# A change to a kernel

A Trainium2 kernel in Tile. Each change is traced through the code before it is run; then its result is given, and at the end why.

## The inputs

From the reference program:

~~~python
D_MODEL = 1024
BATCH = 1
SEQ = 1024
DEPTH = 2
N_MIXERS = 4
DN_ALPHA = (2.0 * DEPTH) ** 0.25
DN_BETA = (8.0 * DEPTH) ** -0.25
LN_EPS = 1e-5
GDN_HEADS = 8
GDN_DK = D_MODEL // GDN_HEADS
GDN_DV = D_MODEL // GDN_HEADS
GDN_CONV = 4
GDN_CHUNK = 64
RET_HEADS = 4
RET_DK = D_MODEL // RET_HEADS
RET_DV = 2 * D_MODEL // RET_HEADS
RET_CHUNK = 128
RET_ROPE_BASE = 10000.0
GMLP_CHUNK = 128
GMLP_WIDTH = 2 * D_MODEL
GMLP_GROUPS = 8
SB_HEADS = 16
SB_DH = D_MODEL // SB_HEADS
SB_BLOCK = 128
FFN_HIDDEN = ((8 * D_MODEL // 3 + 255) // 256) * 256
FFN_CONV = 3
kernel_name = 'hybrid_interleaved_gdn_ret_gmlp_sb_trunk'
F32 = jnp.float32
_drawn_inputs = setup_inputs
def setup_inputs(seed: int = 0) -> dict:
    key = jax.random.key(seed)
    ks = jax.random.split(key, 32)
    D, F = D_MODEL, FFN_HIDDEN
    def nrm(i, shape, scale):
        return jax.random.normal(ks[i], shape, F32) * scale
    gdn_qkv = 2 * GDN_HEADS * GDN_DK + GDN_HEADS * GDN_DV
    gdn_in = gdn_qkv + GDN_HEADS * GDN_DV + 2 * GDN_HEADS
    ret_in = 2 * RET_HEADS * RET_DK + 2 * RET_HEADS * RET_DV
    a_vals = jax.random.uniform(ks[14], (GDN_HEADS,), F32, 1.0, 16.0)
    dt = jnp.exp(jax.random.uniform(ks[15], (GDN_HEADS,), F32, math.log(1e-3), math.log(1e-1)))
    return {
        'x': nrm(0, (BATCH, SEQ, D), 1.0),
        'c': nrm(1, (BATCH, D), 1.0),
        'cond_w': nrm(2, (D, D), D ** -0.5),
        'cond_b': nrm(3, (D,), 0.01),
        'ada_w': nrm(4, (DEPTH, D, 6 * D), 0.1 * D ** -0.5),
        'ada_b': nrm(5, (DEPTH, 6 * D), 0.01),
        'ln_g': 1.0 + nrm(6, (DEPTH, 2, D), 0.02),
        'ln_b': nrm(7, (DEPTH, 2, D), 0.02),
        'ffn_up': nrm(8, (DEPTH, D, 2 * F), D ** -0.5),
        'ffn_conv_w': nrm(9, (DEPTH, FFN_CONV, F), FFN_CONV ** -0.5),
        'ffn_conv_b': nrm(10, (DEPTH, F), 0.01),
        'ffn_down': nrm(11, (DEPTH, F, D), DN_BETA * F ** -0.5),
        'gdn_w_in': nrm(12, (D, gdn_in), D ** -0.5),
        'gdn_conv_w': nrm(13, (GDN_CONV, gdn_qkv), GDN_CONV ** -0.5),
        'gdn_a_log': jnp.log(a_vals),
        'gdn_dt_bias': dt + jnp.log(-jnp.expm1(-dt)),
        'gdn_norm_w': 1.0 + nrm(16, (GDN_DV,), 0.02),
        'gdn_w_out': nrm(17, (GDN_HEADS * GDN_DV, D), DN_BETA * (GDN_HEADS * GDN_DV) ** -0.5),
        'ret_w_in': nrm(18, (D, ret_in), D ** -0.5),
        'ret_w_out': nrm(19, (RET_HEADS * RET_DV, D), DN_BETA * (RET_HEADS * RET_DV) ** -0.5),
        'gmlp_w_in': nrm(20, (D, 2 * GMLP_WIDTH), D ** -0.5),
        'gmlp_ln_g': 1.0 + nrm(21, (GMLP_WIDTH,), 0.02),
        'gmlp_ln_b': nrm(22, (GMLP_WIDTH,), 0.02),
        'gmlp_w_s': nrm(23, (GMLP_GROUPS, GMLP_CHUNK, GMLP_CHUNK), GMLP_CHUNK ** -0.5),
        'gmlp_b_s': 1.0 + nrm(24, (GMLP_GROUPS, GMLP_CHUNK), 0.01),
        'gmlp_w_out': nrm(25, (GMLP_WIDTH, D), DN_BETA * GMLP_WIDTH ** -0.5),
        'sb_w_in': nrm(26, (D, 3 * D), D ** -0.5),
        'sb_w_out': nrm(27, (D, D), DN_BETA * D ** -0.5),
    }
def setup_inputs(seed=0):
    import zlib
    import numpy as np
    out = dict(_drawn_inputs(seed))
    spreads = {}
    factors = {'cond_b': 32.393, 'ada_b': 4.77, 'ffn_conv_b': 8.0, 'gdn_norm_w': 22.961}
    for name, (base, spread) in spreads.items():
        noise = np.random.default_rng([zlib.crc32(name.encode()), seed]).standard_normal(out[name].shape)
        drawn = base * np.exp(spread * noise) if base else spread * noise
        out[name] = __import__('jax').numpy.asarray(drawn.astype(out[name].dtype))
    for name, factor in factors.items():
        out[name] = (out[name] * factor).astype(out[name].dtype)
    return out
~~~

## The kernel

This version passes the check below. Parts that the changes do not touch are left out, as marked.

~~~python
import math
from contextlib import ExitStack, nullcontext
import numpy as np
import concourse.bass as bass
from concourse import mybir
from concourse._compat import with_exitstack
F32 = mybir.dt.float32
F32R = mybir.dt.float32r
AF = mybir.ActivationFunctionType
ALU = mybir.AluOpType
AX = mybir.AxisListType
P = 128
D = 1024
S = 1024
KT = D // P
HALF = 512
NCH = S // P
GH = 8
RH = 4
F = 2816
NF = F // P
HP = 3000
ABLK = ("11", "12", "22", "S1", "S2", "S3", "S4")
ALPHA = 4.0 ** 0.25
BAL = {"r11": 0, "r12": 0, "r22": 0, "rS1": 0, "rS2": 0, "rS3": 0, "rS4": 0, "rw21": 0, "rwT1": 0, "rwT2": 0, "rwT3": 0, "rwT4": 0, "rn": 0, "rh": 1, "011": 0, "012": 0, "022": 0, "0S1": 0, "0S2": 0, "0S3": 0, "0S4": 0, "0w21": 0, "0wT1": 0, "0wT2": 0, "0wT3": 0, "0wT4": 0, "0n": 1, "0h": 0, "f11": 0, "f12": 0, "f22": 0, "fS1": 0, "fS2": 0, "fS3": 0, "fS4": 0, "fw21": 0, "fwT1": 0, "fwT2": 0, "fwT3": 0, "fwT4": 0, "fn": 1, "fh": 0, "gw": 0, "gh": 0, "gn": 3, "b1": 0, "b2": 0, "b3": 0, "b4": 0, "bT": 0, "ba": 0, "rw11": 0, "rw22": 0, "0w11": 0, "0w22": 0, "fw11": 0, "fw22": 0}
LN_EPS = 1e-5
@with_exitstack
def trunk_kernel(ctx: ExitStack, tc, A):
    nc = tc.nc
    pe, act, dve, pool, sp = nc.tensor, nc.scalar, nc.vector, nc.gpsimd, nc.sync
    cp = ctx.enter_context(tc.tile_pool(name="cp", bufs=1))
    sb = ctx.enter_context(tc.tile_pool(name="sb", bufs=1))
    ps = ctx.enter_context(tc.tile_pool(name="ps", bufs=4, space=bass.MemoryType.PSUM))
    dr = ctx.enter_context(tc.tile_pool(name="dr", bufs=1, space=bass.MemoryType.DRAM))
    BUFS = {"hTa": 8, "hTb": 8, "qkv": 24, "aux": 4, "auh": 8, "lane": 4, "cv": 4, "ada": 1,
            "wr": 2, "wh": 2, "wl": 2, "t2": 3, "sm": 14, "sm2": 6, "st": 8, "s8": 6, "S": 4, "qx": 3, "fs": 1, "xT": 2}
    def tl(tag, shape, dt=F32, name=None):
        return sb.tile(shape, dt, tag=tag, name=name or tag, bufs=BUFS[tag])
    def two(tag, dt=F32, name=None):
        if tag in ("qkv", "auh"):
            return tl(tag, [P, HALF], dt, name), tl(tag, [P, HALF], dt, name)
        t = tl(tag, [P, 2, HALF], dt, name)
        return t[:, 0], t[:, 1]
    def ct(name, shape, dt=F32):
        return cp.tile(shape, dt, tag=name, name=name)
    def acc_tile():
        return ps.tile([P, HALF], F32, tag="acc", name="acc", bufs=4)
    def mm_tile():
        return ps.tile([P, HALF], F32, tag="mm", name="mm", bufs=2)
    def sc_tile():
        return ps.tile([P, HALF], F32, tag="sc", name="sc", bufs=2)
    def acc4():
        return [acc_tile(), acc_tile(), acc_tile(), acc_tile()]
    def bc(ap, n):
        return ap.unsqueeze(2).to_broadcast([ap.shape[0], ap.shape[1], n])
    def bm(ap, n):
        return ap.unsqueeze(1).to_broadcast([ap.shape[0], n, ap.shape[1]])
    def v4(ap):
        return ap.rearrange("p (c f) -> p c f", f=P)
    def flat(ap):
        return ap.rearrange("p a b -> p (a b)")
    def hs(half):
        return slice(half * HALF, (half + 1) * HALF)
    xs = [dr.tile([S, D], F32, tag=f"xs{i}", name=f"xs{i}") for i in range(3)]
    oTd = [dr.tile([GH, P, S], F32, tag="oTd0", name="oTd0")]
    def split(dst_h, dst_l, src, eng=dve):
        act.activation(dst_h, src, AF.Copy)
        eng.tensor_tensor(dst_l, src, dst_h, ALU.subtract)
    anchor = {}
    def after(key):
        return tc.issue_after(anchor[key].ins) if key in anchor else nullcontext()
    def kn(ap):
        return ap.rearrange("p (k n) -> p k n", n=P)
    def load_w(src, tags=("wh", "wl"), raw="wr", eng=dve):
        wr = tl(raw, [P, D])
        anchor["w"] = sp.dma_start(wr, src)
        wh = tl(tags[0], [P, D], F32R, name="wh")
        wl = tl(tags[1], [P, D], F32R, name="wl")
        split(wh, wl, wr, eng)
        return kn(wh), kn(wl)
    def mm3(acc, w, k, hl, first, last, mm=pe.matmul):
        wh, wl = w
        mm(acc, wl[:, k], hl[0], start=first, stop=False)
        mm(acc, wh[:, k], hl[1], start=False, stop=False)
        mm(acc, wh[:, k], hl[0], start=False, stop=last)
    bg = []
    bg_ps = [None]
    bg_tag = ["xT"]
    def bg_step(tile=mm_tile):
        bg_ps[0] = tile
        if bg:
            bg.pop(0)()
    def gemm_feat(src, hT_, step=True):
        w = load_w(src)
        accs = [acc_tile() for _ in hT_]
        for a, ht in zip(accs, hT_):
            for k in range(KT):
                mm3(a, w, k, ht[k], k == 0, k == KT - 1)
        if step:
            bg_step(acc_tile)
        return accs
# ... lines 102 to 115 left out
    def col_sum(a, tile=None):
        pt = (tile or mm_tile)()
        for j in range(4 * len(a)):
            pe.matmul(pt[:, j:j + 1], a[j // 4][:, j % 4 * P:j % 4 * P + P], ones[:, 0:1], start=True, stop=True)
        return pt
    def by_cols(banks, w, v, k):
        for j, bank in enumerate(banks):
            pe.matmul(bank[:, 0:1], w[:, j * P:(j + 1) * P], v[:, k:k + 1], start=(k == 0), stop=(k == KT - 1))
# ... lines 124 to 138 left out
    ident, m_incl, m_low = [cst[:, i * P:(i + 1) * P] for i in range(3)]
    def vcol(name):
        a, n = VC[name]
        return vc[:, a:a + n]
# ... lines 143 to 151 left out
    def bias_cols(i, j):
        return ada_b[:, i * 48 + j * 8:i * 48 + j * 8 + 8]
    def row_load(src, key=None, eng=sp, tag="auh"):
        t = two(tag, F32, "rowb")
        with after(key):
            for hf in range(2):
                eng.dma_start(t[hf], src[:, hs(hf)].to_broadcast([P, HALF]))
        return t
# ... lines 160 to 207 left out
    def fold(i, which, ln_idx):
        sh, sc = vecs[i, 3 * which], vecs[i, 1 + 3 * which]
        g = ln_gc[:, ln_idx * 8:ln_idx * 8 + 8]
        b = ln_bc[:, ln_idx * 8:ln_idx * 8 + 8]
        scale = ct(f"fs{i}{which}", [P, KT])
        shift = ct(f"fh{i}{which}", [P, KT])
        dve.tensor_mul(scale, sc, g)
        dve.tensor_mul(shift, sc, b)
        dve.tensor_add(shift, shift, sh)
        return scale, shift
    def build_one(tag, xts, scale, shift, f, eng=dve):
        pt = mm_tile()
        for t in range(4):
            pe.transpose(pt[:, t * P:(t + 1) * P], xts[t][:, f * P:(f + 1) * P], ident)
        tmp = tl("t2", [P, HALF])
        act.activation(tmp, pt, AF.Identity, bias=shift[:, f:f + 1], scale=scale[:, f:f + 1])
        ht = two(tag, F32R, "hT")
        split(ht[0], ht[1], tmp, eng)
        return ht
    def build_hT(tag, xts, scale, shift, fr=range(KT)):
        return [build_one(tag, xts, scale, shift, f) for f in fr]
    def load_row(src, half, t, key=None, tag="lane"):
        xt = tl(tag, [P, D], name="xt")
        r0 = half * HALF + t * P
        with after(key), after("w" if key is None else None):
            sp.dma_start(xt, src[r0:r0 + P, :])
        return xt
    def mma(acc, t, a, w, first, last, mm):
        sl = slice(t * P, (t + 1) * P)
        mm(acc, a[1][:, sl], w[0], start=first, stop=False)
        mm(acc, a[0][:, sl], w[1], start=False, stop=False)
        mm(acc, a[0][:, sl], w[0], start=False, stop=last)
    def add_row(st, col, xv, c):
        dve.scalar_tensor_tensor(xv, xv, ALPHA, c, ALU.mult, ALU.add, accum_out=st[:, col:col + 1])
    def row_stats(st, xt):
        dve.tensor_tensor(st[:, 2:3], st[:, 0:1], st[:, 1:2], ALU.add)
        dve.tensor_scalar(st[:, 2:3], st[:, 2:3], -1.0 / D, None, ALU.mult)
        for h2 in range(2):
            act.activation(sc_tile(), xt[:, hs(h2)], AF.Square, bias=st[:, 2:3], accum_out=st[:, 4 + h2:5 + h2])
        dve.tensor_tensor(st[:, 4:5], st[:, 4:5], st[:, 5:6], ALU.add)
        dve.tensor_scalar(st[:, 4:5], st[:, 4:5], 1.0 / D, LN_EPS, ALU.mult, ALU.add)
        pool.tensor_tensor(st[:, 3:4], st[:, 4:5], mhalf[:, 0:1], ALU.pow)
    def row_bn(st, xt, mv):
        dve.bn_aggr(mv[:, 0:2], st)
        dve.tensor_scalar(mv[:, 2:3], mv[:, 1:2], LN_EPS, None, ALU.add)
        pool.tensor_tensor(mv[:, 3:4], mv[:, 2:3], mhalf[:, 0:1], ALU.pow)
    def normalize(xt, st, on_act):
        if on_act:
            dve.tensor_tensor(st[:, 2:3], st[:, 2:3], st[:, 3:4], ALU.mult)
            act.activation(xt, xt, AF.Identity, bias=st[:, 2:3], scale=st[:, 3:4])
        else:
            dve.tensor_scalar(xt, xt, st[:, 2:3], st[:, 3:4], ALU.add, ALU.mult)
    def proj_ln(half, nk, get_hl, wsrc, xsrc, G, key=None, final=None, hooks=(), per=2, tag="lane", done=None):
        hooks = list(hooks)
        xts = []
# ... lines 263 to 267 left out
        stats = [tl("st", [P, 2, 6]) for _ in range(4)]
        def mmt(acc, t, hl, w, kk, first, last):
            sl = slice(t * P, (t + 1) * P)
            wh, wl = w
            ns = slice(kk * 4, kk * 4 + 4)
            pe.matmul(acc, hl[1][:, sl], wh[:, ns], start=first, stop=False)
            pe.matmul(acc, hl[0][:, sl], wl[:, ns], start=False, stop=False)
            pe.matmul(acc, hl[0][:, sl], wh[:, ns], start=False, stop=last)
        for nh in range(2):
# ... lines 277 to 297 left out
            for t in range(4):
                for n, (hl, w, kk) in enumerate(tail):
                    mmt(accs[t], t, hl, w, kk, False, n == 3)
                tmp = tl("t2", [P, HALF])
                dve.tensor_mul(tmp, accs[t], G[nh])
# ... lines 303 to 305 left out
                if nh == 1:
                    mv = tl("s8", [P, 4], name="mv")
                    row_bn(stats[t], xts[t], mv)
                    dve.tensor_scalar(xts[t], xts[t], mv[:, 0:1], mv[:, 3:4], ALU.subtract, ALU.mult)
        if done:
            for k in range(nk - 4, nk):
# ... lines 312 to 314 left out
        return xts
    def ln_store(half, t, xts, dst, key):
        r0 = half * HALF + t * P
        anchor[key] = act.dma_start(dst[r0:r0 + P, :], xts[t])
    def gain_rows(n, key, tag="auh"):
        return [row_load(A[nm][n:n + 1, :], key, sp, tag) for nm in ("ln_g", "ln_b")]
    xg = [dr.tile([S, D], F32, tag=f"xg{i}", name=f"xg{i}") for i in range(3)]
    def ln_hooks(half, xts, tag, vecs2, out, dst, key, npool=0):
        def build(f):
            out.append(build_one(tag, xts, *vecs2(), f, pool if f < npool else dve))
        return ([lambda f=f: build(f) for f in range(KT)]
                + [lambda t=t: ln_store(half, t, xts, dst, key) for t in range(4)])
    def build_T(B, xts, scale, shift, tags):
        tags = dict(zip(("T1", "T2", "T3", "T4", "22"), tags))
        tags["12"] = tags["T1"]
        for nm in tags:
            B[nm] = [None] * 4
        def put(nm, k, src, eng=dve):
            t = two(tags[nm], F32R, nm)
            split(t[0], t[1], src, eng)
            B[nm][k] = t
        def load(f, tag):
            pt = mm_tile()
            for t in range(4):
                pe.transpose(pt[:, t * P:(t + 1) * P], xts[t][:, f * P:(f + 1) * P], ident)
            tmp = tl(tag, [P, HALF], name="bt")
            act.activation(tmp, pt, AF.Identity, bias=shift[:, f:f + 1], scale=scale[:, f:f + 1])
            return tmp
        def joined(hl):
            pt = mm_tile()
            for n, t in enumerate(hl):
                pe.matmul(pt, ident_r, t, start=n == 0, stop=n == 1)
            return pt
        raw = []
        for k, tg in enumerate((("qkv", "qkv"), ("qkv", "qkv"), ("t2", "t2"), ("t2", "ada"))):
            b12, b22 = load(k, tg[0]), load(4 + k, tg[1])
            put("12", k, b12)
            put("22", k, b22)
            raw.append((b12, b22))
        def rest():
            for k in range(4):
                t1, b22 = raw[k]
                x11 = joined(B["11"][k])
                dve.tensor_sub(b22, b22, t1)
                put("T3", k, b22)
                dve.tensor_add(b22, b22, x11)
                put("T2", k, b22)
                dve.tensor_sub(t1, t1, x11)
                put("T1", k, t1)
                dve.tensor_sub(b22, joined(B["21"][k]), b22)
                put("T4", k, b22)
        return rest
    xin = A["x"]
    gdn_cw = vcol("gdn_conv")
    norm_w = vcol("norm_w")
    def conv_half(tile_idx, acc, half, o, prev):
        raw = tl("cv", [P, 516], name="raw")
        if half == 0:
            pool.memset(raw[:, 0:3], 0.0)
        else:
            pool.tensor_copy(raw[:, 0:3], prev[:, HALF:HALF + 3])
        act.activation(raw[:, 3:515], acc, AF.Copy)
        w = gdn_cw[:, tile_idx * 4:tile_idx * 4 + 4]
        oh = o[half]
        act.activation(oh, acc, AF.Copy, scale=w[:, 3:4])
        for j in range(1, 4):
            dve.scalar_tensor_tensor(oh, raw[:, 3 - j:515 - j], w[:, 3 - j:4 - j], oh, ALU.mult, ALU.add)
# ... lines 382 to 405 left out
    first = [None, GH, GH + 1, GH + 2]
# ... lines 407 to 409 left out
    def load_first(n):
        ti = first[n]
        src = A["gdn_wab"] if ti is None else A["gdn_wqkv"][ti]
        ws.append(load_w(src, ("wh", "wl") if n < 2 else ("aux", "aux"), "hTa"))
    def mod_loads(g):
        w = mw[g] = [tl("hTb" if g < 2 else "qkv", [P, HALF] if g > 1 else [P, 2, HALF], name="mvw") for _ in range(4 if g < 2 else 8)]
        for j, t in enumerate(w):
            sp.dma_start(t, A["ada0"][g][:, 2 * j:2 * j + 2] if g < 2 else A["ada0"][g][:, j])
    def mod_cols(g):
        w = mw[g]
        n = 2 * P if g == 0 else HALF
        a = tl("t2", [P, HALF], name="mva")[:, 0:n]
        bank = [sc_tile(), sc_tile()] if g == 0 else None
        for k in range(KT):
            wk = w[k // 2][:, k % 2] if g < 2 else w[k]
            if k == 0:
                dve.tensor_scalar(a, wk[:, 0:n], e[:, 0:1], None, ALU.mult)
            else:
                dve.scalar_tensor_tensor(a, wk[:, 0:n], e[:, k:k + 1], a, ALU.mult, ALU.add)
            if g == 0:
                by_cols(bank, wk[:, n:], e, k)
        pt = mm_tile()
        for j in range(n // P):
            pe.matmul(pt[:, j:j + 1], a[:, j * P:(j + 1) * P], ones[:, 0:1], start=True, stop=True)
        c = slice(2 * g, 2 * g + 2)
        dve.scalar_tensor_tensor(sc1[:, c], pt[:, 0:2], 1.0, bias_cols(0, 1)[:, c], ALU.add, ALU.add)
        if g == 0:
            for j in range(2):
                dve.tensor_add(sh1[:, j:j + 1], bank[j][:, 0:1], bias_cols(0, 0)[:, j:j + 1])
        else:
            dve.tensor_add(sh1[:, c], pt[:, 2:4], bias_cols(0, 0)[:, c])
    xT = {}
    def turn(half, f):
        pt = mm_tile()
        for t in range(4):
            pe.transpose(pt[:, t * P:(t + 1) * P], xt[half][t][f // 4][:, f % 4 * P:(f % 4 + 1) * P], ident)
        return pt
    def hold(half, fs):
        for f in fs:
            if half == 0 and f > 3:
                if f % 2 == 0:
                    xT["w"] = tl("wr", [P, 2, HALF], name="xT")
                t = xT["w"][:, f % 2]
            else:
                t = tl("auh" if half else "xT", [P, HALF], name="xT")
            act.activation(t, turn(half, f), AF.Copy)
            xT[half, f] = t
    def first_k(half, f):
        src = xT[half, f] if (half, f) in xT else turn(half, f)
        tmp = tl("t2", [P, HALF])
        act.activation(tmp, src, AF.Identity, bias=sh1[:, f:f + 1], scale=sc1[:, f:f + 1])
        ht = two(("hTa", "hTb")[half], F32R, "hT")
        split(ht[0], ht[1], tmp)
        hT[half].append(ht)
        if accs[half] is None:
            accs[half] = [sc_tile(), sc_tile()] if half else acc4()
        for n, acc in enumerate(accs[half]):
            mm3(acc, ws[n], f, ht, f == 0, f == KT - 1)
    xt = [[tl("lane", [P, 2, HALF], name="xt") for _ in range(4)], [[None, None] for _ in range(4)]]
    xt[0] = [(t[:, 0], t[:, 1]) for t in xt[0]]
    def load_x(half, c):
        for t in range(4):
            if half:
                xt[1][t][c] = tl("auh", [P, HALF], name="xt")
            r0 = half * HALF + t * P
            sp.dma_start(xt[half][t][c], xin[r0:r0 + P, hs(c)])
    mod_loads(0)
    load_x(0, 0)
    load_first(0)
    mod_cols(0)
    hold(0, range(2, 4))
    for n in range(1, 4):
        load_first(n)
    mod_loads(1)
    load_x(0, 1)
    first_k(0, 0)
    first_k(0, 1)
    mod_cols(1)
    hold(0, range(4, 8))
    mod_loads(2)
    load_x(1, 0)
    first_k(0, 2)
    first_k(0, 3)
    mod_cols(2)
    hold(1, range(4))
    mod_loads(3)
    load_x(1, 1)
    first_k(0, 4)
    first_k(0, 5)
    mod_cols(3)
    for f in range(4):
        first_k(1, f)
    first_k(0, 6)
    first_k(0, 7)
    for f in range(4, 8):
        first_k(1, f)
    abh = []
    prevs = {}
    def first_out(n, half, acc):
        ti = first[n]
        if ti is None:
            t = tl("cv", [P, 516], name="ab")
            act.activation(t[:, 0:HALF], acc, AF.Copy)
            abh.append(t)
            return
        if half == 0:
            feats[ti] = two("qkv", F32, "qkv")
        prevs[ti] = conv_half(ti, acc, half, feats[ti], prevs.get(ti))
    for half in range(2):
        for n, acc in enumerate(accs[half]):
            first_out(n, half, acc)
    m_lowr = ct("m_lowr", [P, P], F32R)
    act.activation(m_lowr, m_low, AF.Copy)
    ident_r = ct("ident_r", [P, P], F32R)
    act.activation(ident_r, ident, AF.Copy)
    def c64(name, dt=F32):
        return ct(name, [P, NCH, GH], dt)
    U, DT, R, St = {}, {}, {}, {}
    cj, ir = {}, {}
    RTX = {}
    clk = [0.0]
    pin = [None]
    events = {}
    def pq(inst, cost):
        if pin[0] is not None:
            tc.add_manual_dep(inst.ins, pin[0].name,
                              mybir.DependencyInfo(mybir.DependencyClass.NoSync, mybir.DependencyReason.DATA),
                              reason="issue order")
        pin[0] = inst.ins
        clk[0] += cost
    def pm(out, lhsT, rhs, start=True, stop=True, cost=0.216, **kw):
        pq(pe.matmul(out, lhsT, rhs, start=start, stop=stop, **kw), cost)
    def ptr(out, src):
        pq(pe.transpose(out, src, ident), 0.109)
    def after_ev(*names):
        return ("ev", names)
    def emit(name, lat=0.0):
        events[name] = clk[0] + lat
    def run(todo):
        pin[0] = None
# ... lines 550 to 582 left out
    def fx(ti, n):
        return feats[ti][n // 4][:, n % 4 * P:(n % 4 + 1) * P]
    def q4s(q4):
        return slice(q4 * 4, (q4 + 1) * 4)
    free = {"qkv": BUFS["qkv"] - 2 * (len(first) - 1), "lane": 4, "aux": 4, "auh": 8, "t2": 3}
    def take(tag, n):
        while free[tag] < n:
            yield lambda: free[tag] >= n
        free[tag] -= n
    def give(tag, n):
        free[tag] += n
# ... lines 594 to 624 left out
    Ld = dr.tile([GH, P, S], F32, tag="Ld", name="Ld")
    mneg = ct("mneg", [P, P])
    dve.tensor_scalar(mneg, m_incl, 1e30, -1e30, ALU.mult, ALU.add)
    def decay(h):
        for q4 in range(2):
            yield from take("t2", 2)
            gm = [tl("t2", [P, 4, P], F32R, name="gm") for _ in range(2)]
            for t, g in zip(gm, (gh64, gl64)):
                pool.tensor_tensor(t, bm(m_incl, 4), bc(g[:, q4s(q4), h], P), ALU.mult)
            yield LAT["gm"]
            pt = mm_tile()
            pm(pt, m_lowr, gm[1], start=True, stop=False)
            pm(pt, m_lowr, gm[0], start=False, stop=True)
            dve.tensor_tensor(U[h][:, q4s(q4)], v4(pt), bm(mneg, 4), ALU.add)
            give("t2", 2)
# ... lines 640 to 675 left out
    def t_solve(qd_):
# ... lines 677 to 679 left out
        X = tl("lane", [P, 32, 32], name="X")
# ... lines 681 to 686 left out
        Y = tl("lane", [P, 32, 32], name="Y")
        dve.transpose(flat(Y), flat(X))
        T = tl("lane", [P, 32, 32], name="T")
# ... lines 690 to 700 left out
        RX = tl("lane", [P, 32, 32], name="RX")
        dve.transpose(flat(RX), flat(T))
        TP = tl("lane", [P, 32, 32], name="TP")
        act.activation(TP, T.rearrange("p i j -> p j i"), AF.Copy)
        TX = tl("lane", [P, 32, 32], name="TX")
# ... lines 706 to 711 left out
    def rx(h, n):
        return R[h][n // 4][:, n % 4 * P:n % 4 * P + P]
    def dx_(h, n):
        return DT[h, n // 4][:, n % 4 * P:n % 4 * P + P]
    def t_chain(p):
        heads = pairs[p]
        yield after_ev(("T", p // 2), ("Dt", p - 1))
        RX, TX = RTX[p // 2]
# ... lines 720 to 828 left out
            tiles = [tl("auh", [P, HALF], name="DT") for _ in range(2)]
# ... lines 830 to 842 left out
    def vrx(h, n):
        return fx(2 * GH + h, n)
# ... lines 845 to 923 left out
    zd = dr.tile([GH, P, S], F32, tag="zd", name="zd")
    def ssq_late(ti):
        yield LAT["ssq"]
        ssq_tile(ti, ptr)
        emit(("f", ti), 1.0)
# ... lines 929 to 976 left out
    LAT = {"kk": 3.05, "ld": 1.14, "g1": 17.30, "gm": 2.50, "mm": 1.81, "T": 4.98, "X": 3.38, "fs": 2.2, "T0": 5.00, "t1": 1.65, "t2": 2.35, "t3": 1.34, "D": 2.67, "s1": 1.60, "s2": 1.22, "s3": 1.26, "tail": 12.31, "ssq": 9.30, "fv": 2.85}
    pairs = [(2 * p, 2 * p + 1) for p in range(GH // 2)]
    for nm in ("S", "T0", "Dt", "M", "Tq"):
# ... lines 980 to 982 left out
    K, V = GH, 2 * GH
# ... lines 984 to 992 left out
    def gate_phase(units, mixer, n, tags, early=(), held={}):
        raws = []
        for k in range(n):
# ... lines 996 to 1001 left out
            else:
                accs = gemm_feat(units[k], hT)
                for hf in range(2):
                    cv = tl("cv", [P, 516], name="sg")[:, 0:HALF]
                    act.activation(cv, accs[hf], AF.Silu)
                    gs.append(cv)
            raw = held.get(k) or two(tags[k], F32, "raw")
            for hf in range(2):
                if k not in held:
                    anchor["x", mixer] = sp.dma_start(raw[hf], oTd[mixer][k][:, hs(hf)])
                (pool if k in early and hf else dve).tensor_tensor(raw[hf], raw[hf], gs[hf], ALU.mult)
            raws.append(raw)
        return raws
    def out_hl(raws):
        done = {}
        def get(half, k):
            hl = done.pop((half, k), None)
            if hl is None:
                hl = two("hTb", F32R, "hl")
                split(hl[0], hl[1], raws[k][half])
                if len(raws) == GH:
                    done[half, k] = hl
            return hl
        return get
    def c_of(q, a, b):
        if b is None:
            return a
        dve.tensor_tensor(b, a, b, ALU.add)
        return b
    def strassen(hT0, xts, scale, shift, items, tags=("hTb", "hTb", "qkv", "qkv", "aux"), direct=False, beside=None, spare="lane"):
        B = {"11": hT0[:4], "21": hT0[4:]}
        nblk = [0]
        nacc = [0]
        def mm_on(*a, **kw):
            return pe.matmul(*a, skip_group_check=True, **kw)
        def side(n, s):
            out = []
            for u in items[n][:2]:
                w = load_w(u)
                X = acc_tile()
                for i, b in enumerate((("11", "21"), ("12", "22"))[s]):
                    for k in range(4):
                        mm3(X, w, k + 4 * i, B[b][k], i == 0 and k == 0, i == 1 and k == 3)
                out.append(X)
            return out
        ahead, sinks = [], []
        for n in range(2):
            X = side(n, 0)
            if direct:
                sinks.append(items[n][2]())
                for i in range(2):
                    sinks[n](2 * i, X[i], None)
                continue
            ahead.append([tl("cv", [P, 516], name="ah")[:, 0:HALF] for _ in range(2)])
            for t, x in zip(ahead[n], X):
                act.activation(t, x, AF.Copy)
        rest = build_T(B, xts, scale, shift, tags)
        def block(src):
            n = nblk[0]
            nblk[0] += 1
            t = tl(("wh", "wl")[n % 2], [P, 2, HALF], F32R, name="wb")
            split(t[:, 0], t[:, 1], src)
            return kn(t[:, 0]), kn(t[:, 1])
        def prod(src, b, onto=None):
            w = block(src)
            if onto is None:
                nacc[0] += 1
                acc = (acc_tile, acc_tile, sc_tile)[nacc[0] % 3]()
            else:
                acc = onto
            for k in range(4):
                mm3(acc, w, k, B[b][k], onto is None and k == 0, k == 3, mm_on if onto is not None else pe.matmul)
            return acc
        def psub(x, y, op=ALU.subtract):
            t = mm_tile()
            dve.tensor_tensor(t, x, y, op)
            return t
        def wino(n, sink):
            ua, ub = items[n][:2]
            raws = []
            for m, u in ((2 * n, ua), (2 * n + 1, ub)):
                if direct and m % 3 == 0:
                    raws += [tl("xT", [P, HALF], name="wr") for _ in range(2)]
                    for h2 in range(2):
# ... lines 1086 to 1092 left out
            a11, a12, a21, a22 = raws
            def copy_of(X, tag="cv"):
                t = tl(tag, [P, 516] if tag == "cv" else [P, HALF], name="pc")[:, 0:HALF]
                act.activation(t, X, AF.Copy)
                return t
            X = prod(a11, "11")
# ... lines 1099 to 1102 left out
            Z = prod(s1, "T1")
            z5 = copy_of(Z)
            s4 = psub(a12, s2)
            prod(s2, "T2", X)
            u2 = copy_of(X)
            s3 = psub(a11, a21)
            prod(s4, "22", Z)
            sink(1, Z, u2)
            bg_step()
            prod(s3, "T3", X)
            u3 = copy_of(X, "t2")
            sink(3, X, z5)
            sink(2, prod(a22, "T4"), u3)
            bg_step()
        bg_tag[0] = spare
        for n in range(2):
            if not direct:
                sinks.append(items[n][2]())
                for i in range(2):
                    sinks[n](2 * i, ahead[n][i], None)
            X = side(n, 1)
            for i in range(2):
                sinks[n](2 * i + 1, X[i], None)
            if n == 0:
                rest()
            if items[n][3]:
                items[n][3]()
        for n in range(2, len(items)):
            wino(n, items[n][2]())
            if items[n][3]:
                items[n][3]()
        bg_tag[0] = "wr"
        return B
    def ablk_of(src, tag="cv"):
        def ablk(nm, j):
            raw = tl(tag, [P, 516 if tag == "cv" else HALF], name="ar")[:, 0:HALF]
            anchor["w"] = anchor["a"] = sp.dma_start(raw, src[j, ABLK.index(nm)])
            return raw
        return ablk
    def proj_gen(nj, ablk, wsrc, slots, xsrc, G, final, ln_next, tag, ltags, dst, key, mm=pe.matmul, gate=None, gain=None):
        bal = {nm: BAL[ltags[4] + nm] for nm in ABLK + ("w11", "w21", "w22", "wT1", "wT2", "wT3", "wT4", "n", "h")}
        pa = [tl("aux", [P, 2, HALF], name="pa") for _ in range(4)]
        p1 = [pa[t // 2][:, t % 2] for t in range(4)]
# ... lines 1146 to 1148 left out
        C, X, R = {}, {}, {}
        def keep(which, j):
            t = slots[which]
            if t == "qkv":
                return tl(t, [P, HALF], name="Bw")
            if j % 2 == 0:
                box[which] = tl(t, [P, 2, HALF], name="Bw")
            return box[which][:, j % 2]
        src = {"11": "11", "21": "21", "T1": "12", "22": "22", "T4": "21"}
        def load_b(bn, j):
            if bn not in src:
                return
            if bn == "11":
                t = C[j] = keep("c", j)
            elif bn == "T1":
                t = X[j] = keep("x", j)
            else:
                t = R[bn, j] = tl("qkv", [P, HALF], name="Br")
            m = src[bn]
            anchor["w"] = sp.dma_start(t, wsrc[(m[1] == "2") * 1, j][:, hs((m[0] == "2") * 1)])
        def bblk(bn, j):
# ... lines 1170 to 1173 left out
            if bn == "T1":
                t = tl("qkv", [P, HALF], name="Br")
                dve.tensor_tensor(t, X[j], C[j], ALU.subtract)
                return t
            if bn == "T2":
                dve.tensor_tensor(C[j], X[j], C[j], ALU.add)
                return C[j]
            if bn == "T4":
                dve.tensor_tensor(R[bn, j], R[bn, j], C[j], ALU.subtract)
            return R[bn, j]
        ready = {}
        def ops(n):
            if n in ready:
                return ready.pop(n)
            p, j = n // nj, n % nj
            an, bn = prods[p][:2]
            early = not gate and p < (7 if final else 5)
            ra, rb = ablk(an, j), bblk(bn, j)
            last = an == "22"
            at = ltags[0] if last and j >= nj - ltags[3] else ("wl", "hTb", "wr")[n % 3] if early else ("wl", "wr")[n % 2]
            wt = (ltags[1] if last and j >= nj - ltags[2] else ("wh", "hTb", "hTb")[n % 3] if early
                  else ("wh", "auh")[n % 2] if gate and p > 1 else "wh")
            a = two(at, F32R, "ab")
            split(a[0], a[1], ra)
            w = two(wt, F32R, "bb")
            split(w[0], w[1], rb)
            if bn == "22":
                dve.tensor_tensor(X[j], rb, X[j], ALU.subtract)
            with after("a"):
                for st in steps[n + ahead:n + ahead + 1]:
                    load_b(*st)
            return a, w
        def ops_ahead(n):
            if n < len(steps) and not (gate and n <= 2 * nj):
                ready[n] = ops(n)
        xts = [[], []]
        stats = [[], []]
        grows = gain_rows(gain[0], key) if gain else None
        def gain_half(n):
            hf, rs = n // 4, slice(HALF + n % 4 * P, HALF + (n % 4 + 1) * P)
            x = tl("lane", [P, HALF], name="xg")
            with after("w"):
                sp.dma_start(x, gain[1][rs, hs(hf)])
            for r, op in zip(grows, (ALU.mult, ALU.add)):
                dve.tensor_tensor(x, x, r[hf], op)
            act.dma_start(xsrc[rs, hs(hf)], x)
        def xload(half, t):
            xt = load_row(xsrc if half or not gain else gain[1], half, t)
            if half == 0 and gain:
                for r, op in zip(grows, (ALU.mult, ALU.add)):
                    for hf in range(2):
                        dve.tensor_tensor(xt[:, hs(hf)], xt[:, hs(hf)], r[hf], op)
            xts[half].append(xt)
            stats[half].append(flat(tl("st", [P, 2, 6])))
        def last_rows(t):
            xt, st = xts[1][t], stats[1][t]
            mv = tl("s8", [P, 4], name="mv")
            dve.bn_stats(st[:, 0:6], xt[:, hs(0)])
            row_bn(st.rearrange("p (a b) -> p a b", a=2), xt, mv)
            (gB, bB), out = final
            r0 = HALF + t * P
            for h2 in range(2):
                dve.scalar_tensor_tensor(xt[:, hs(h2)], xt[:, hs(h2)], mv[:, 0:1], gB[h2], ALU.subtract, ALU.mult)
            for h2 in range(2):
                dve.scalar_tensor_tensor(xt[:, hs(h2)], xt[:, hs(h2)], mv[:, 3:4], bB[h2], ALU.mult, ALU.add)
                sp.dma_start(out[r0:r0 + P, hs(h2)], xt[:, hs(h2)])
        def late(half, t):
            return final and half and t > 1
        def before_last(t):
            lo, hi = xts[1][t][:, hs(0)], xts[1][t][:, hs(1)]
            dve.bn_stats(stats[1][t][:, 6:12], hi)
            dve.tensor_tensor(p1[t], p1[t], G[0], ALU.mult)
            dve.scalar_tensor_tensor(lo, lo, ALPHA, p1[t], ALU.mult, ALU.add)
# ... lines 1247 to 1261 left out
        def finish(half, t, nh, c):
            add_row(stats[half][t], nh, xts[half][t][:, hs(nh)], c)
        def gained(half, t, nh, c):
            later.append(lambda: dve.tensor_tensor(c, c, G[nh], ALU.mult))
            later.append(lambda: finish(half, t, nh, c))
            if late(half, t):
                later.append(lambda: before_last(t))
        def f1(t, acc):
            act.activation(p1[t], acc, AF.Copy)
        def f2(t, acc):
            c = tl("qkv", [P, HALF], name="c")
            dve.tensor_tensor(c, acc, G[0], ALU.mult)
            c11.append(c)
        def f5(t, acc):
            dve.tensor_tensor(z5[t], acc, p1[t], ALU.add)
        def f3(t, acc):
            z35.append(tl("cv", [P, 516], name="u2")[:, 0:HALF])
            dve.tensor_tensor(z35[t], acc, z5[t], ALU.add)
        def f6(t, acc):
            dve.tensor_tensor(z35[t], acc, z35[t], ALU.add)
            gained(0, t, 1, z35[t])
            later.append(lambda: norm(0, t))
        def f7(t, acc):
            dve.tensor_tensor(z5[t], acc, z5[t], ALU.add)
            gained(1, t, 1, z5[t])
        def f4(t, acc):
            if late(1, t):
                lo = xts[1][t][:, hs(0)]
                dve.tensor_tensor(p1[t], acc, G[0], ALU.mult)
                dve.tensor_tensor(lo, lo, p1[t], ALU.add)
                last_rows(t)
                return
            dve.tensor_tensor(p1[t], acc, p1[t], ALU.add)
            dve.tensor_tensor(p1[t], p1[t], G[0], ALU.mult)
            finish(1, t, 0, p1[t])
            norm(1, t)
# ... lines 1298 to 1300 left out
        steps = [(bn, j) for _, bn, _ in prods for j in range(nj)]
# ... lines 1302 to 1305 left out
        for p, (an, bn, fin) in enumerate(prods):
# ... lines 1307 to 1350 left out
            if p == 6:
                pin[0] = None
            for t in range(4):
                for j, a, w in tail:
                    mma(accs[t], t, a, w, j == 0 and not onto, j == nj - 1,
                        (lambda *x, **kw: pm(*x, skip_group_check=True, **kw)) if p == 6 else mm_)
                fin(t, accs[t])
                yield 0.0
            if p == 1:
                yield "P2"
            if p == 4:
                hooks = [] if final else ln_hooks(0, xts[0], tag, ln_next, outs, dst, key, bal["h"])
                hooks += [lambda t=t: xload(1, t) for t in range(4)]
        if not final:
            for t in range(4):
                ln_store(1, t, xts[1], dst, key)
        return outs, xts[1]
    def proj_st(g):
        while True:
            try:
                next(g)
            except StopIteration as e:
                return e.value
    def layer_tail(i, mix, wout, xsrc, x_mid, x_out, ln_next, final):
        sc2, sh2 = fold(i, 1, 2 * i)
        if i == 0:
            hT0 = []
            get = out_hl(mix)
            G1 = rows[0, 2]
            xts = proj_ln(0, GH, get, wout, xsrc, G1, ("x", i))
            hooks = ln_hooks(0, xts, "hTa", lambda: (sc2, sh2), hT0, x_mid, ("mid", i), BAL["gh"])
            xts = proj_ln(1, GH, get, wout, xsrc, G1, ("x", i), hooks=hooks, tag="aux")
            hooks = ln_hooks(1, xts, "hTa", lambda: (sc2, sh2), [], x_mid, ("mid", i))
            for h in hooks[KT:]:
                h()
        else:
            mix.append((sc2, sh2))
            hT0, xts = proj_st(mix[0])
        bg_ada(i, 5, "row")
# ... lines 1390 to 1394 left out
        ad = dr.tile([NF // 2, 7, P, HALF], F32, tag=f"ad{i}", name=f"ad{i}")
        up = A["ffn_up"][i]
        spare = ("aux", "lane")[i]
        def pair_items(fp):
            g, o = [], []
            def gate_start():
                g.extend(tl(spare, [P, D], name="g") for _ in range(2))
                def gate(q, a, b):
                    dst = g[q // 2][:, hs(q % 2)]
                    if b is None:
                        act.activation(dst, a, AF.Copy)
                    else:
                        dve.tensor_tensor(dst, a, b, ALU.add)
                return gate
            def conv():
                for q in range(4):
# ... lines 1411 to 1421 left out
                    o.append(t)
            def store(nm, q):
                sp.dma_start(ad[fp, ABLK.index(nm)], o[q])
            def up_start():
# ... lines 1426 to 1441 left out
        strassen(hT0, xts, sc2, sh2, [it for fp in range(NF // 2) for it in pair_items(fp)], ("hTb", "hTb", "qkv", "qkv", ("lane", "aux")[i]), spare=spare)
        slots = {"c": "hTa", "x": "qkv"}
# ... lines 1444 to 1457 left out
    def next0():
        if not fbox:
            while bg:
                bg_step()
            fbox["f"] = fold(1, 0, 1)
        return fbox["f"]
    h0, xts = layer_tail(0, raws, A["gdn_wout"], xin, xs[0], xs[1], next0, False)
# ... lines 1465 to 1472 left out
    def trig():
        if not cs:
            for nm in ("cosT", "sinT"):
                cs[nm] = two("auh", F32, nm)
                for hf in range(2):
                    sp.dma_start(cs[nm][hf], A[nm][:, hs(hf)])
        return cs["cosT"], cs["sinT"]
    qd = dr.tile([2, RH, 2, P, S], F32, tag="qd", name="qd")
    gd = dr.tile([16, P, S], F32, tag="gd", name="gd")
    od = dr.tile([8, 7, P, HALF], F32, tag="od", name="od")
# ... lines 1483 to 1503 left out
    def gate_item(u):
        def start():
            def sink(q, a, b):
                c = c_of(q, a, b) if b is not None else tl("cv", [P, 516], name="sg")[:, 0:HALF]
                act.activation(c, a if b is None else c, AF.Silu)
                act.dma_start(gd[u + q // 2][:, hs(q % 2)], c)
            return sink
        return A["ret_wg"][u], A["ret_wg"][u + 1], start, None
# ... lines 1512 to 1531 left out
    B = strassen(h0, xts, sc_r, sh_r, order, ("hTa", "aux", "qkv", "qkv", "hTa"), True, scale_rows)
# ... lines 1533 to 1565 left out
        s4 = slice(n % 4 * P, (n % 4 + 1) * P)
# ... lines 1567 to 1587 left out
    def core(h):
# ... lines 1589 to 1596 left out
        for n in range(NCH):
# ... lines 1598 to 1601 left out
            if n < NCH - 1:
# ... lines 1603 to 1616 left out
                yield RL["p"]
            po = sc_tile()
            sT = r["s"]
            pm(po, sT[:, 1], vh, start=True, stop=False)
            pm(po, sT[:, 0], vl, start=False, stop=False)
            pm(po, sT[:, 0], vh, start=False, stop=(n == 0))
            if n > 0:
                for j in range(2):
                    pm(po, r["qx"][:, j], St[:, j], start=False, stop=(j == 1), cost=0.857)
            give("qkv", 2)
            yield [(-0.1, ret_back(h, n, po))]
            yield RL["c"]
            St, r = Sn, rn
        emit(("core", h))
    def ret_back(h, n, po):
        st = tl("st", [P, 2, 6], name="rst")
        dve.bn_stats(st[:, 0], po)
        mv = tl("s8", [P, 4], name="mv")
        dve.bn_aggr(mv[:, 0:2], st[:, 0])
        dve.tensor_scalar(mv[:, 2:3], mv[:, 1:2], 1e-6, None, ALU.add)
        pool.tensor_tensor(mv[:, 3:4], mv[:, 2:3], mhalf[:, 0:1], ALU.pow)
        on = tl("t2", [P, HALF], name="on")
        dve.tensor_scalar(on, po, mv[:, 0:1], mv[:, 3:4], ALU.subtract, ALU.mult)
        yield RL["b"]
        sl = slice(n * P, (n + 1) * P)
        g = tl("cv", [P, 516], name="gt")[:, 0:HALF]
        sp.dma_start(v4(g), gd[4 * h:4 * h + 4, :, sl].rearrange("j p t -> p j t"))
        pt = mm_tile()
        for j in range(4):
            ptr(pt[:, j * P:(j + 1) * P], on[:, j * P:(j + 1) * P])
        ot = tl("cv", [P, 516], name="ot")[:, 0:HALF]
        dve.tensor_mul(ot, pt, g)
        s4 = slice(n % 4 * P, (n % 4 + 1) * P)
        def pair_view(t):
            return t.rearrange("p (j a f) -> p a j f", a=2, f=P)
        def blk(nm):
            return od[2 * h:2 * h + 2, ABLK.index(nm), :, s4].rearrange("j p t -> p j t")
        ov = pair_view(ot)
        if n < 4:
            for a, nm in enumerate(("11", "12")):
                anchor["x", 1] = act.dma_start(blk(nm), ov[:, a])
            if n == 3:
                emit(("ob", h), RL["o"])
            return
        pv = pair_view(tl("cv", [P, 516], name="op")[:, 0:HALF])
        for a, nm in enumerate(("11", "12")):
            sp.dma_start(pv[:, a], blk(nm))
        act.dma_start(blk("22"), ov[:, 1])
        for d, x, y, op, nm in ((ov[:, 0], ov[:, 0], ov[:, 1], ALU.add, "S1"), (pv[:, 0], ov[:, 0], pv[:, 0], ALU.subtract, "S2"),
                                (pv[:, 1], pv[:, 1], pv[:, 0], ALU.subtract, "S4"), (ov[:, 1], ov[:, 1], pv[:, 0], ALU.subtract, "S3")):
            pool.tensor_tensor(d, x, y, op)
            sp.dma_start(blk(nm), d)
    def load_qk(h, j):
        out = []
        for hf in range(2):
            t = two(("aux", "auh")[j], F32, "qk")
            for d in range(2):
                sp.dma_start(t[d], qd[j, h, d][:, hs(hf)])
            out.append(t)
        return out
    RL = {"v": 2.57, "q": 5.9, "f": 3.35, "p": 0.55, "c": 2.75, "b": 3.21, "o": 4.42}
    va = [[] for _ in range(RH)]
    def ret_fill():
# ... lines 1680 to 1684 left out
        slots = {"c": "hTb", "x": "hTb"}
        mix.append(proj_gen(8, ablk_of(od, "qkv"), A["ret_wout"], slots, xg[0], rows[1, 2], None,
                            lambda: mix[1], "hTa", ("qkv", "hTb", 4, 4, "r"), xs[2], ("mid", 1), pm, lambda j: after_ev(("ob", j // 2))))
        for r in mix[0]:
            if r == "P2":
# ... lines 1690 to 1692 left out
    bg_tag[0] = "xT"
    events["core", -1] = clk[0]
    free["qkv"] = 20
    run([(0.0, ret_fill())] + [(-1.0, core(h)) for h in range(RH)])
    bg_tag[0] = "wr"
    layer_tail(1, mix, None, xs[1], xs[2], A["out"], None, True)
_PARTS = [("cond_b", 8), ("ada_b", 96), ("ln_g", 32), ("ln_b", 32), ("gdn_conv", 96), ("norm_w", 1),
          ("ffn_conv0", 3 * NF), ("ffn_conv1", 3 * NF), ("ffn_convb0", NF), ("ffn_convb1", NF), ("zeta", RH)]
VC = {}
# ... lines 1702 to 1706 left out
def _units(w):
    k, n = w.shape
    return w.reshape(k // P, P, n // P, P).transpose(2, 1, 0, 3).reshape(n // P, P, (k // P) * P)
def _kunits(w):
    k, n = w.shape
    return w.reshape(k // 256, 2, P, n // HALF, HALF).transpose(3, 0, 2, 1, 4).reshape(n // HALF, k // 256, P, 1024)
def _cols(v):
    return v.reshape(-1, P).T
# ... lines 1715 to 1770 left out
def kernel(**inputs):
# ... lines 1772 to 1776 left out
    for name, a in _layout({k: np.asarray(v) for k, v in inputs.items()}).items():
        a = np.ascontiguousarray(a)
        arrays[f"in_{name}"] = a
        A[name] = nc.dram_tensor(f"in_{name}", a.shape, mybir.dt.from_np(a.dtype), kind="ExternalInput").ap()
    A["out"] = nc.dram_tensor("out_0_dram", (S, D), F32, kind="ExternalOutput").ap()
# ... lines 1782 to 1786 left out
~~~

## The check

Each version is built for the chip and then run in the instruction-level simulator with its race detector on. The run must end, and the outputs must be finite and agree with the reference within bounds. A version can fail by a data race, a semaphore race, a deadlock, NaN or inf, wrong values, a read of memory that it has not written, or a refusal by the build. The simulator fills memory that was never written with NaN and refuses most reads of bytes that still belong to an earlier tile. Tile gives a tile its slot at its first write; tiles of one tag take their slots in the order in which the code first writes them, while other ready work may be reordered; a deadlock over slots is found when the kernel is built. The race detector takes semaphore waits and drains, with what follows from them, as order. Queue order serves between TensorE's matmuls and transposes, except in the row-tile case below; on another engine it does not order a compute instruction's write after an earlier compute instruction's read, whatever the distance. It also counts as data races, when nothing orders them, two engines on one PSUM bank and 32-partition quadrant, reads included; two matmuls from different row tiles of one tiling mode into one bank and quadrant; and two Pool instructions in which different Q7 cores both read or both write the same 16 partitions, the cores being counted from each operand's start partition. A wait on an engine's compute instruction covers its earlier compute instructions. Most reads of SBUF or PSUM bytes last written under another tensor's name are refused, padding included.

## Change 1, to the kernel above

~~~diff
--- before.py
+++ after.py
@@ -324,7 +324,7 @@
             out.append(build_one(tag, xts, *vecs2(), f, pool if f < npool else dve))
         return ([lambda f=f: build(f) for f in range(KT)]
                 + [lambda t=t: ln_store(half, t, xts, dst, key) for t in range(4)])
-    def build_T(B, xts, scale, shift, tags):
+    def build_T(B, xts, scale, shift, tags, direct):
         tags = dict(zip(("T1", "T2", "T3", "T4", "22"), tags))
         tags["12"] = tags["T1"]
         for nm in tags:
@@ -351,6 +351,28 @@
             put("12", k, b12)
             put("22", k, b22)
             raw.append((b12, b22))
+        def states():
+            banks = [(mm_tile, sc_tile)[k % 2]() for k in range(4)]
+            first = [True] * 4
+            for nm, parts, sign in (("T1", (("11", 1), ("12", -1)), -1), ("T2", (("22", 1),), 1),
+                                    ("T3", (("11", -1),), 1), ("T4", (("11", 1), ("21", -1)), -1)):
+                for k in range(4):
+                    n = len(parts) * 2
+                    for i, (b, sg) in enumerate(parts):
+                        for j in range(2):
+                            pm(banks[k], ident_r if sg > 0 else m_lowr, B[b][k][j], start=first[k],
+                               stop=2 * i + j == n - 1, skip_group_check=True)
+                            first[k] = False
+                    t = two(tags[nm], F32R, nm)
+                    if sign > 0:
+                        split(t[0], t[1], banks[k])
+                    else:
+                        act.activation(t[0], banks[k], AF.Copy, scale=-1.0)
+                        dve.scalar_tensor_tensor(t[1], banks[k], -1.0, t[0], ALU.mult, ALU.subtract)
+                    B[nm][k] = t
+                yield
+        if not direct:
+            return states()
         def rest():
             for k in range(4):
                 t1, b22 = raw[k]
@@ -1034,14 +1056,16 @@
         nacc = [0]
         def mm_on(*a, **kw):
             return pe.matmul(*a, skip_group_check=True, **kw)
-        def side(n, s):
+        def side(n, s, mm=pe.matmul, before=None):
             out = []
             for u in items[n][:2]:
                 w = load_w(u)
+                if before:
+                    next(before, None)
                 X = acc_tile()
                 for i, b in enumerate((("11", "21"), ("12", "22"))[s]):
                     for k in range(4):
-                        mm3(X, w, k + 4 * i, B[b][k], i == 0 and k == 0, i == 1 and k == 3)
+                        mm3(X, w, k + 4 * i, B[b][k], i == 0 and k == 0, i == 1 and k == 3, mm)
                 out.append(X)
             return out
         ahead, sinks = [], []
@@ -1055,7 +1079,7 @@
             ahead.append([tl("cv", [P, 516], name="ah")[:, 0:HALF] for _ in range(2)])
             for t, x in zip(ahead[n], X):
                 act.activation(t, x, AF.Copy)
-        rest = build_T(B, xts, scale, shift, tags)
+        rest = build_T(B, xts, scale, shift, tags, direct)
         def block(src):
             n = nblk[0]
             nblk[0] += 1
@@ -1120,10 +1144,15 @@
                 sinks.append(items[n][2]())
                 for i in range(2):
                     sinks[n](2 * i, ahead[n][i], None)
-            X = side(n, 1)
+            if not direct:
+                if n == 0:
+                    pin[0] = None
+                X = side(n, 1, pm, rest)
+            else:
+                X = side(n, 1)
             for i in range(2):
                 sinks[n](2 * i + 1, X[i], None)
-            if n == 0:
+            if n == 0 and direct:
                 rest()
             if items[n][3]:
                 items[n][3]()
@@ -1374,6 +1403,7 @@
     def layer_tail(i, mix, wout, xsrc, x_mid, x_out, ln_next, final):
         sc2, sh2 = fold(i, 1, 2 * i)
         if i == 0:
+            act.activation(m_lowr, ident, AF.Copy, scale=-1.0)
             hT0 = []
             get = out_hl(mix)
             G1 = rows[0, 2]
~~~

### Trace

1. Hunks in order.
 - `build_T` gains `direct`.
 - A generator `states()` is added. It takes four PSUM banks (two `mm`, two `sc`), multiplies `ident_r` or `m_lowr` with the B blocks into them, and writes the T1..T4 tiles (tags `hTb`, `hTb`, `qkv`, `qkv`). It is returned when `not direct`.
 - `side` gains `mm` and `before`. It calls `next(before, None)` after each `load_w`, before `acc_tile()`.
 - The `build_T` call passes `direct`.
 - The main n loop runs `side(n, 1, pm, rest)` when not direct, with `pin[0] = None` at n = 0. `rest()` remains only for direct.
 - `layer_tail(0)` overwrites `m_lowr` with `-ident`.

2. Does the algebra match the old `rest()`? Old: T3 = B22-B12, T2 = T3+B11, T1 = B12-B11, T4 = B21-T2. New bank states:
 - after T1's parts it holds B11-B12, written negated: B12-B11.
 - after +B22 it holds B11-B12+B22 = T2.
 - after -B11 it holds B22-B12 = T3.
 - after +B11-B21 it holds T2-B21, negated: B21-T2.
 The low part `-1.0 * bank - t[0]` is right too. All four agree.

3. Are the accumulate flags sound? `first[k]` is true for one matmul per bank. Later ones use `start=False`, which adds where the bits are set, as the Trainium skill's PSUM page states. That first matmul covers 128 partitions and 512 columns, so every bit is set. VectorE and ScalarE reads leave the bits alone. `stop` followed by more matmuls goes with `skip_group_check=True`.

4. Are the operands legal? `scalar_tensor_tensor(t[1], banks[k], -1.0, t[0], ...)` has one PSUM input and one SBUF input. `split` has the same. `pm` forwards `skip_group_check` through `**kw`, and `mm3` passes only `start` and `stop`. Shapes are [128,128] against [128,512].

5. Who reads `m_lowr` after it is overwritten? The printed reader is `decay`, traced before `layer_tail(0, ...)`. The overwrite comes after it in the code, so Tile orders it as write after read. The write also comes before `states()` in both layers. Hidden lines are not guessed at.

6. How many `hTb` slots do the tiles need, and when? `BUFS["hTb"]` is 8, and `two("hTb", F32R)` is one tile [P,2,HALF] per call. The FFN call passes `("hTb", "hTb", "qkv", "qkv", ("lane", "aux")[i])`. So T1 and T2 are `hTb`, and `tags["12"] = tags["T1"]` is `hTb` as well.
 - `put("12", k, b12)` for k = 0..3 takes 4 slots.
 - T1 for k = 0..3 takes 4 more, 8 in all.
 - T2 for k = 0 needs a ninth tile, so some earlier one must be released.
 T1 is read only in `wino`, by `prod(s1, "T1")`, after this loop. The only tiles that can release are B12's.

7. When is B12 last read? `side(n, 1)` reads `("12", "22")`: `mm3(X, w, k + 4 * i, B[b][k], ...)`. It runs for n = 0 and n = 1, two units each. The last reader of B12[0] is therefore the second unit of `side(1, 1)`.

8. The order of the four advances, by hand:
 - n = 0, unit 0: T1 state, then X (call it Xa).
 - n = 0, unit 1: T2 state, then Xb.
 - n = 1, unit 0: T3 state, then Xc.
 - n = 1, unit 1: T4 state, then Xd.
 Each matmul of states and X goes through `pm`, which adds `tc.add_manual_dep(inst.ins, pin[0].name, ...)` on the previous one. TensorE thus gets the fixed chain T1, Xa, T2, Xb, T3, Xc, T4, Xd. `pin[0] = None` is set only at n = 0. Even a hidden reset between n = 0 and n = 1 would leave T3, Xc, T4, Xd chained within `side(1, 1)`.

9. Could T2's slots become free before they are needed? Follow k = 0:
 - `split(t[0], t[1], banks[0])` for T2 writes a new `hTb` tile, so it waits for B12[0]'s release, hence for Xd.
 - Xd is chained after Xc and T4, and Xc after T3's matmuls.
 - T3's first matmul writes `banks[0]`, the very bank that T2's `split` reads. It is a write after that read, so it must wait for both the ScalarE copy and the VectorE subtract of T2.
 - Those are the instructions waiting for the slot.
 The loop is T2 split → slot of B12 → Xd → T3 matmul → T2 split. It has no way out.

10. Did the old code have the same ring? It asked for `hTb` tiles beyond 8 as well: B12 four, then T2_0, T1_0, T2_1, T1_1, then T2_2. There `side(1, 1)` used plain `pe.matmul` on `acc` banks, with no chain and no dependence on the T writes. Those matmuls could be scheduled ahead and release B12. What is new is the chain together with banks carried across states.

11. Could one of the other B12 tiles serve first? All four B12 tiles are read by Xd, and T2 needs four slots. Any one of them waits for Xd, so the choice of slot does not help.

12. Remaining places. `acc` holds Xa, Xb, Xc and Xd, four of four, with sinks between the pairs. The `mm` and `sc` banks stay taken from the first T1 matmul to the T4 split. Whether `items[0][3]` needs one of them lies partly in omitted lines and is left open. `qkv` is not needed to reach the ring. Direct mode takes none of these branches.

13. Weighing. The algebra, flags and operands hold. The slot ring of step 9 depends on no timing and is met first in layer 0's FFN, at the T2 state, when Tile allocates slots. The forecast is a deadlock found as the kernel is built, before any value is computed.

Verdict before the run: it deadlocks (chance of passing: 4 in 100).

### Result

The version deadlocked.

~~~text
DeadlockException: Deadlock detected!
Tile wr_13521 (needed by I-13523, InstDMACopy from kernel.py::1110) is waiting for a slot of tag 'xT' of pool 'sb' (bufs=2); all of that tag's slots are held by wr_13376, wr_13377.
Tile Bw_10725 (needed by I-10726, InstDMACopy from kernel.py::1197) is waiting for a slot of tag 'hTa' of pool 'sb' (bufs=8); all of that tag's slots are held by hT_6554, hT_6602, hT_6626, hT_6650, hT_6758, hT_6768, hT_6808, hT_6818.
Tile sinT_13339 (needed by I-13341, InstDMACopy from kernel.py::1508) is waiting for a slot of tag 'auh' of pool 'sb' (bufs=8); all of that tag's slots are held by cosT_13335, cosT_13336, rowb_10717, rowb_10718, rowb_10721, rowb_10722, rowb_7731, rowb_7732.
Tile T2_7213 (needed by I-7214, InstActivation from kernel.py::67) is waiting for a slot of tag 'hTb' of pool 'sb' (bufs=8); all of that tag's slots are held by 12_7072, 12_7092, 12_7112, 12_7132, T1_7156, T1_7163, T1_7170, T1_7177.
Tile wb_7417 (needed by I-7418, InstActivation from kernel.py::67) is waiting for a slot of tag 'wh' of pool 'sb' (bufs=2); all of that tag's slots are held by wh_7284, wh_7339.
Tile wb_7437 (needed by I-7438, InstActivation from kernel.py::67) is waiting for a slot of tag 'wl' of pool 'sb' (bufs=2); all of that tag's slots are held by wl_7285, wl_7340.
Tile wr_7575 (needed by I-7576, InstDMACopy from kernel.py::1113) is waiting for a slot of tag 'wr' (without tag= or offset=, a tile's tag is its name) of pool 'sb' (bufs=2); all of that tag's slots are held by wr_7413, wr_7415.
Tile mm_7435 (needed by I-7436, InstTensorTensor from kernel.py::1101) is waiting for a slot of tag 'mm' (without tag= or offset=, a tile's tag is its name) of pool 'ps' (bufs=2); all of that tag's slots are held by mm_7148, mm_7150.
If the tiles on a line above must be live at the same time, raise bufs= for their tag or give some of them another tag.
  line 1812, in kernel: with _tile.TileContext(nc, schedule_with_timeline_sim=True) as tc:
~~~

## Trying a fix

Step 9 of the trace found this fault. `T2_7213` is the ninth `hTb` tile, and `12_7072` to `12_7132` and `T1_7156` to `T1_7177` hold the eight slots. The repair must let the `X` matmuls release `12` without waiting for T3, so `side` drops `pm`; the states keep it.

~~~diff
--- before.py
+++ after.py
@@ -1148,5 +1148,5 @@
                 if n == 0:
                     pin[0] = None
-                X = side(n, 1, pm, rest)
+                X = side(n, 1, before=rest)
             else:
                 X = side(n, 1)
~~~

Xd then needs only its weights, the `12` and `22` blocks and an `acc` bank, so it can precede T3 and free four `hTb` slots for T2. Data dependences still order the states on their banks. The four `mm` and `sc` banks stay held until T4, but the first `mm` waiter named is the later `psub` tile, which speaks against a second ring in layer 0. Left-out lines that use `qkv`, `sc` or `m_lowr` are the remaining risk. Chance of passing: 77 in 100.

The patched version passed the check.

The run confirms that taking the `X` matmuls of `side(n, 1)` out of the `pm` chain cures the fault in the build and the simulator; the patched version was not run on a chip. The states stay on TensorE in their own chain. The try says that the repair must take this way, which is too strict: the message also names more buffers or another tag, and four further slots for T2 would open this ring too, where there is room for them. Given up is the fixed interleaving of states and `X` products, and the `mm` parameter of `side` now has no caller that sets it.

## Why change 1 failed

The deciding rule is that a slot returns only after its tile's last reader. The check's statement of slots at first write and the message support it; the `pm` edge comes from the code. Before the change, `side(1, 1)` used unpinned `pe.matmul` on `acc` banks, with no dependence on the T writes, so the last readers of `12` could go ahead of any T tile that waited for a slot.

On a chip. The build stops while the instructions are being ordered, so no program exists and nothing reaches a chip.

The trace in hindsight. Step 9 decided it, resting on the count in step 6, the last reader in step 7 and the chain in step 8. Step 10 named the protection that the patched version restores: the `X` matmuls may again go ahead of the T states. Step 8's doubt about a hidden pin reset does not matter, since T3 to Xd is chained inside `side(1, 1)`. Step 12 left `items[0][3]` open; the passing run shows that it closes no second ring in the patched version. The same run bears out steps 2 to 4 within the check's bounds and shows no hidden later reader of `m_lowr` that fails the check, which step 5 had left open.

To carry over. When a change adds order between instructions, here by an issue chain and by PSUM banks carried across stages, count the tag's slots at each stage. Where a new tile needs a slot that is still held, check that the last reader of the tile to be released does not stand, directly or through others, behind an instruction that waits for the new tile's write.
